# A change to a kernel

A Trainium2 kernel in raw Bass. Each change is traced through the code before it is run; then its result is given, and at the end why.

## The inputs

From the reference program:

~~~python
D_MODEL = 1024
BATCH = 1
SEQ = 1024
DEPTH = 2
N_EVEN = (DEPTH + 1) // 2
N_ODD = DEPTH // 2
POOL_WIDTH = D_MODEL // 2
POOL_WINDOWS = (2, 4, 8, 16)
POOL_GROUPS = len(POOL_WINDOWS)
POOL_GROUP_DIM = POOL_WIDTH // POOL_GROUPS
DIFF_WIDTH = D_MODEL // 2
DIFF_HEAD_DIM = 64
DIFF_HEADS = DIFF_WIDTH // (2 * DIFF_HEAD_DIM)
EVEN_INNER = POOL_WIDTH + DIFF_WIDTH
EVEN_IN_COLS = POOL_WIDTH + 3 * DIFF_WIDTH + EVEN_INNER
EVEN_SPLITS = (POOL_WIDTH, POOL_WIDTH + DIFF_WIDTH, POOL_WIDTH + 2 * DIFF_WIDTH, POOL_WIDTH + 3 * DIFF_WIDTH)
ATTN_BLOCK = 128
RET_HEADS = 8
RET_KEY_DIM = D_MODEL // RET_HEADS
RET_VAL_DIM = D_MODEL // RET_HEADS
RET_QK = RET_HEADS * RET_KEY_DIM
RET_INNER = RET_HEADS * RET_VAL_DIM
RET_IN_COLS = 2 * RET_QK + 2 * RET_INNER
RET_SPLITS = (RET_QK, 2 * RET_QK, 2 * RET_QK + RET_INNER)
RET_CHUNK = 128
EPS = 1e-6
kernel_name = "hybrid_pool_diffattn_retention_gated"
_drawn_inputs = setup_inputs
def setup_inputs(seed: int = 0) -> dict:
    key = jax.random.key(seed)
    ks = jax.random.split(key, 24)
    f32 = jnp.float32
    nrm = lambda k, shape, scale: jax.random.normal(k, shape, f32) * scale
    E, O = N_EVEN, N_ODD
    return {
        "x": jax.random.normal(ks[0], (BATCH, SEQ, D_MODEL), f32),
        "even_ln": 1.0 + nrm(ks[1], (E, D_MODEL), 0.05),
        "even_w_in": nrm(ks[2], (E, D_MODEL, EVEN_IN_COLS), D_MODEL ** -0.5),
        "even_pool_w": nrm(ks[3], (E, POOL_GROUPS, POOL_GROUP_DIM, POOL_GROUP_DIM), POOL_GROUP_DIM ** -0.5),
        "even_pool_scale": 1.0 + nrm(ks[4], (E, POOL_WIDTH), 0.1),
        "even_q_gain": 1.0 + nrm(ks[5], (E, DIFF_HEAD_DIM), 0.05),
        "even_k_gain": 1.0 + nrm(ks[6], (E, DIFF_HEAD_DIM), 0.05),
        "even_lam_q1": nrm(ks[7], (E, DIFF_HEAD_DIM), 0.1),
        "even_lam_k1": nrm(ks[8], (E, DIFF_HEAD_DIM), 0.1),
        "even_lam_q2": nrm(ks[9], (E, DIFF_HEAD_DIM), 0.1),
        "even_lam_k2": nrm(ks[10], (E, DIFF_HEAD_DIM), 0.1),
        "even_head_gain": 1.0 + nrm(ks[11], (E, 2 * DIFF_HEAD_DIM), 0.05),
        "even_w_out": nrm(ks[12], (E, EVEN_INNER, D_MODEL), EVEN_INNER ** -0.5),
        "odd_ln": 1.0 + nrm(ks[13], (O, D_MODEL), 0.05),
        "odd_w_in": nrm(ks[14], (O, D_MODEL, RET_IN_COLS), D_MODEL ** -0.5),
        "odd_norm_g": 1.0 + nrm(ks[15], (O, RET_INNER), 0.05),
        "odd_norm_b": nrm(ks[16], (O, RET_INNER), 0.02),
        "odd_w_out": nrm(ks[17], (O, RET_INNER, D_MODEL), RET_INNER ** -0.5),
    }
def setup_inputs(seed=0):
    import zlib
    import numpy as np
    out = dict(_drawn_inputs(seed))
    spreads = {}
    factors = {'even_q_gain': 3.042,
     'even_k_gain': 2.947,
     'even_lam_k1': 33.104,
     'even_lam_q2': 8.0,
     'even_lam_k2': 31.451,
     'even_head_gain': 2.743,
     'odd_norm_b': 6.076,
     'even_lam_q1': 8.0,
     'odd_norm_g': 2.935}
    for name, (base, spread) in spreads.items():
        noise = np.random.default_rng([zlib.crc32(name.encode()), seed]).standard_normal(out[name].shape)
        drawn = base * np.exp(spread * noise) if base else spread * noise
        out[name] = __import__('jax').numpy.asarray(drawn.astype(out[name].dtype))
    for name, factor in factors.items():
        out[name] = (out[name] * factor).astype(out[name].dtype)
    return out
~~~

## The kernel

This version passes the check below. Parts that the changes do not touch are left out, as marked.

~~~python
import concourse.bass as bass
from concourse import mybir
from contextlib import ExitStack
from functools import partial
import math
D = 1024
SEQ = 1024
P = 128
KT = D // P
NB = SEQ // P
HALF = 512
AH = 4
PG = 4
RH = 8
EPS = 1e-6
LAM_INIT = 0.8 - 0.6 * math.exp(0.0)
NEG = -1e30
OUT0 = 4 * AH + 2 * PG
IN1 = OUT0 + D // P
OUT1 = IN1 + 4 * RH
TILES = OUT1 + D // P
PHASE_TILE = (0, OUT0, IN1, OUT1)
K_ORDER = ([*range(KT)], [4, 5, 6, 7, 3, 2, 1, 0], [*range(KT)], [*range(KT)])
COLS = dict(g0=(0, 8), g1=(8, 8), pool_scale=(16, 4), q_gain=(20, 1), k_gain=(21, 1), head_gain=(22, 1),
            norm_g=(23, 8), norm_b=(31, 8), lam=(39, 256))
N_COLS = 295
CONST = dict(ident=(0, 128), causal=(128, 128), zeta=(256, 8), xi=(264, 8), decay=(272, 8),
             undecay=(280, 8), maps=(288, 2), ones=(290, 1), inv_count=(291, 64))
N_CONST = 355
WARM_UP = 4
Z_LAG = 3
def retention_tile(h, b):
    if h < Z_LAG:
        return 2 * IN1 + 6 * h + b - 2 if b >= 2 else None
    if h < RH:
        return 2 * IN1 + 6 * Z_LAG + 8 * (h - Z_LAG) + b
    return 2 * IN1 + 6 * Z_LAG + 8 * (RH - Z_LAG) + b if b < 2 * Z_LAG else None
def score_parts(b):
    keys = P * (b + 1)
    return [(c, min(HALF, keys - c)) for c in range(0, keys, HALF)]
def turn_parts(b):
    return [(k, min(4, b + 1 - k)) for k in range(0, b + 1, 4)]
def block_before(a, b, lag):
    n = NB * a + b - lag
    return (n // NB, n % NB) if 0 <= n < AH * NB else None
def numbered(keys):
    keys = list(keys)
    assert len(set(keys)) == len(keys)
    return {k: i + 1 for i, k in enumerate(keys)}
SCORES = numbered(("score", a, b, m, i) for a in range(AH) for b in range(NB) for m in range(2)
                  for i in range(len(score_parts(b))))
BLOCKS = numbered((a, b) for a in range(AH) for b in range(NB))
def turn_steps():
    for h in range(AH + 1):
        for b in range(NB):
            if block_before(h - 1, b, 1):
                a1, b1 = block_before(h - 1, b, 1)
                for i in range(len(turn_parts(b1))):
                    yield ("probs", a1, b1, i)
            if h == 0 and b == 3:
                yield ("stat", 0)
            if h == 0 and b == 4:
                yield from [("rms", 0, 0), ("rms", 0, 1)]
            if h >= 1 and b == 1:
                yield from [("v", h - 1, 0), ("v", h - 1, 1)]
            if b == 2 and h >= 2:
                yield from [("headout", h - 2, 0), ("headout", h - 2, 1)]
            if h < AH:
                if b == (4 if h else 5):
                    yield ("qstat", h)
                if b == 5:
                    yield ("kstat", h)
                if b == 6:
                    yield from [("qnorm", h, 0), ("qnorm", h, 1)]
                if b == 7:
                    yield from [("knorm", h, 0), ("knorm", h, 1)]
            if h == AH and b >= 3 and b % 2:
                yield from [("pool", (b - 3) // 2, 0), ("pool", (b - 3) // 2, 1)]
    for i in range(len(turn_parts(NB - 1))):
        yield ("probs", AH - 1, NB - 1, i)
    yield from [("pool", PG - 1, 0), ("pool", PG - 1, 1)]
    yield from [("headout", AH - 1, 0), ("headout", AH - 1, 1)]
    for h in range(RH + 1):
        for b in range(NB):
            if h == 0 and b == 4:
                yield ("stat", 1)
            if h == 0 and b == 5:
                yield from [("rms", 1, 0), ("rms", 1, 1)]
            if h >= 1 and b == 5:
                yield from [("ry", h - 1, 0), ("ry", h - 1, 1)]
            if b == 6 and h < RH:
                yield from [("rk", h, 0), ("rk", h, 1)]
            if b == 7 and h < RH:
                yield from [("rv", h, 0), ("rv", h, 1)]
TURN = numbered(turn_steps())
POWERS = numbered(
# ... lines 97 to 100 left out
WIDE = numbered([("zeros",), ("stat", 0)] + [(c, h) for h in range(AH) for c in "qk"] + [("stat", 1)])
GATES = numbered([("head", a) for a in range(AH)] + [("pool", i, f) for i in range(PG) for f in range(2)]
                 + [("ret", a) for a in range(RH - 1)] + [("ret", RH - 1, 0), ("ret", RH - 1, 1)])
RET_STEPS = ("scores0", "scores1", "add0", "add1", "out0", "out1")
def ret_step(a, name):
    return len(RET_STEPS) * a + RET_STEPS.index(name) + 1
def build_trunk(nc, xT, w_stream, cols_in, const_in, dist_in, pool_w_in, x1T, outT):
    fp32, f32r = mybir.dt.float32, mybir.dt.float32r
    ACT, ALU, AX = mybir.ActivationFunctionType, mybir.AluOpType, mybir.AxisListType
    with ExitStack() as ctx:
        def sb(name, shape, dt=fp32):
            return ctx.enter_context(nc.sbuf_tensor(name, shape, dt))
        def sem(name):
            return ctx.enter_context(nc.semaphore(name))
        x_hi = sb("x_hi", [P, KT, SEQ], f32r)
        x_lo = sb("x_lo", [P, KT, SEQ], f32r)
        state = sb("state", [P, KT, SEQ])
# ... lines 118 to 125 left out
        rms_sq = sb("rms_sq", [P, NB])
        squares = sb("squares", [P, SEQ])
        wide = sb("wide", [P, NB, P])
        qT = sb("qT", [P, 2, SEQ])
        kT = sb("kT", [P, 2, SEQ])
        vT = sb("vT", [P, SEQ])
        v = sb("v", [P, NB, P])
        alibi = sb("alibi", [P, SEQ])
# ... lines 134 to 158 left out
        def col(name, i=0, n=1):
            at, _ = COLS[name]
            return cols[:, at + i:at + i + n]
        def con(name, i=0, n=1):
            at, _ = CONST[name]
            return const[:, at + i:at + i + n]
        ident, causal = con("ident", 0, P), con("causal", 0, P)
        def chunks(ap):
            return ap.rearrange("p (n d) -> p n d", n=NB)
        r_qT, r_kT, r_v = qT[:, 0, :], kT[:, 0, :], v
        k_hat, r_state = chunks(probs[:, 0, 0, :]), chunks(probs[:, 0, 1, :])
        masked, y = chunks(probs[:, 1, 0, :]), chunks(probs[:, 1, 1, :])
        z_now = head_norm[:, :, :].rearrange("p n d -> p (n d)")
        z_last = head_out[:, :, :].rearrange("p n d -> p (n d)")
        residual = probs[:, 1].rearrange("p m (i s) -> p (m i) s", s=HALF)
        square_ring = probs[:, 0].rearrange("p m (i s) -> p (m i) s", s=HALF)
        u_raw, window_sum = (qT[:, 0, :], vT), (kT[:, 0, :], squares)
        pooled = head_norm[:, :, :].rearrange("p n d -> p (n d)")
        pool_gate = (qT[:, 0, :], vT)
        bank = [ctx.enter_context(nc.psum_tensor(f"bank{i}", [P, HALF], fp32)) for i in range(8)]
        ps_proj, ps_turn, ps_score, ps_out = bank[0:2], bank[2:4], bank[4:7], bank[7]
        ps_ret = dict(scores0=bank[4], scores1=bank[5], add0=bank[6], add1=bank[7], out0=bank[4], out1=bank[5])
# ... lines 181 to 202 left out
        s_first = sem("s_first")
# ... lines 204 to 206 left out
        s_exps = sem("s_exps")
        s_link = sem("s_link")
        s_sqh = sem("s_sqh")
        s_score = sem("s_score")
        s_biased = sem("s_biased")
        s_max = sem("s_max")
        s_exp = sem("s_exp")
# ... lines 214 to 217 left out
        s_pool = sem("s_pool")
# ... lines 219 to 223 left out
        def z_buffer(h, b):
            return z_last if b in (2, 3) else z_now
        def placed(t, f):
            return s_placed[f], t + 1
        def turned(key):
            n = TURN[key] - 1
            return s_turned[n % 2], n // 2 + 1
        def ready(phase, k, f):
            if phase == 0:
                return s_x[k][f], 16
            if phase == 1:
                return turned(("headout", k - PG, f)) if k >= PG else (s_mix0, 2 * (PG - 1 - k) + f + 1)
            if phase == 2:
                return placed(OUT0 + k, f)
            return s_mix, 2 * k + f + 1
        def half(f):
            return slice(f * HALF, (f + 1) * HALF)
        def tok(n):
            return slice(n * P, (n + 1) * P)
        block = ctx.enter_context(nc.Block())
        @block.sync
        def _(sp):
# ... lines 246 to 248 left out
            def load_weights(t):
                if t >= 2:
                    sp.wait_ge(s_wlo, t - 1)
                sp.dma_start(w_raw[:, t % 2], w_stream[t]).then_inc(s_raw[t % 2], 16)
# ... lines 253 to 258 left out
            for t in range(2, TILES + 4):
                if t < TILES:
                    load_weights(t)
                for layer, first, source in ((0, OUT0, xT_v), (1, OUT1, x1_v)):
# ... lines 263 to 274 left out
                    if 0 <= e < KT:
                        for f in range(2):
                            sp.wait_ge(*placed(first + e, f))
                            if layer:
                                sp.dma_start(out_v[:, e, half(f)], state[:, e, half(f)]).then_inc(s_out, 16)
                            else:
                                sp.dma_start(x1_v[:, e, half(f)], state[:, e, half(f)]).then_inc(s_x1, 16)
            sp.wait_ge(s_out, 16 * 2 * KT)
        @block.gpsimd
        def _(pool):
            nc.gpsimd.memset(minus_half[:], -0.5).then_inc(s_half, 1)
            pool.wait_ge(s_half, 1)
            def argument(key):
                if key[0] in ("head", "group"):
                    return s_powin, key[1] + 1 + (AH if key[0] == "group" else 0)
                return turned(key if key[0] == "stat" else (key[0] + "stat", key[1]))
            levels = [0]
            def windows(i):
                pool.wait_ge(*placed(OUT0 - 2 * PG + i, 1))
                if i:
                    pool.wait_ge(s_pool, i)
                for j in range(PG - i):
                    total, into, shift = window_sum[(j - 1) % 2] if j else u_raw[i % 2], window_sum[j % 2], 1 << j
                    nc.gpsimd.tensor_copy(into[:, 0:shift], total[:, 0:shift])
                    nc.gpsimd.tensor_tensor(into[:, shift:], total[:, shift:], total[:, 0:SEQ - shift],
                                            ALU.add).then_inc(s_level, 1)
                    levels[0] += 1
                    pool.wait_ge(s_level, levels[0])
            for key, i in POWERS.items():
                n = 16 if key[0] in ("q", "k") else NB
                pool.wait_ge(*argument(key))
                nc.gpsimd.tensor_tensor(pow_out[:, i % 2, 0:n], pow_in[:, 0:n], minus_half[:, 0:n],
                                        ALU.pow).then_inc(s_pow, 1)
# ... lines 308 to 311 left out
        def _(pe):
            def project(n, *steps):
                t, f = n // 2, n % 2
                if f == 0:
# ... lines 316 to 332 left out
            def turn_bank(key):
                n = TURN[key] - 1
                if n >= 2:
                    pe.wait_ge(s_turned[n % 2], n // 2)
                return ps_turn[n % 2]
            def turn4(key, source, *after):
                if after:
                    pe.wait_ge(*after)
                into = turn_bank(key)
                for i in range(4):
                    last = nc.tensor.transpose(into[:, tok(i)], source(i), ident)
                last.then_inc(s_turn, 1)
            def both_halves(name, *rest, source, after):
                return [partial(turn4, (name, *rest, f), lambda i, f=f: source(4 * f + i), *after) for f in range(2)]
            def turn_wide(name, *rest, column):
                return both_halves(name, *rest, source=lambda i: wide[:, i, :], after=(s_wide, WIDE[column]))
            def token_stats(layer):
                pe.wait_ge(s_acc, 2 * KT * (layer + 1))
                into = turn_bank(("stat", layer))
                for n in range(NB):
                    last = nc.tensor.matmul(into[:, n:n + 1], squares[:, tok(n)], con("ones"), start=True, stop=True)
                last.then_inc(s_turn, 1)
            def head_stats(name, h, squared):
                pe.wait_ge(s_sqh, squared)
                into = turn_bank((name, h))
                for n in range(NB):
                    last = nc.tensor.matmul(into[:, 2 * n:2 * n + 2], squares[:, tok(n)], con("maps", 0, 2),
                                            start=True, stop=True)
                last.then_inc(s_turn, 1)
            def scores(a, b):
                if b == 0:
                    pe.wait_ge(*turned(("knorm", a, 1)))
                for m in range(2):
                    rows = slice(64 * m, 64 * m + 64)
                    for i, (c, n) in enumerate(score_parts(b)):
                        step = SCORES["score", a, b, m, i]
                        if step > 3:
                            pe.wait_ge(s_biased, step - 3)
                        nc.tensor.matmul(ps_score[(step - 1) % 3][:, 0:n], qT[rows, a % 2, tok(b)],
                                         kT[rows, a % 2, c:c + n], start=True, stop=True).then_inc(s_score, 1)
            def turn_probs_part(a, b, i, k0, n):
                pe.wait_ge(s_comb, BLOCKS[a, b])
                into = turn_bank(("probs", a, b, i))
                for j in range(n):
                    last = nc.tensor.transpose(into[:, tok(j)], probs[:, b % 2, 0, tok(k0 + j)], ident)
                last.then_inc(s_turn, 1)
            def turn_probs(a, b):
                return [partial(turn_probs_part, a, b, i, k0, n) for i, (k0, n) in enumerate(turn_parts(b))]
            def values(a, b):
                if b == 0:
                    pe.wait_ge(*turned(("v", a, 0)))
                    pe.wait_ge(*turned(("v", a, 1)))
                pe.wait_ge(*turned(("probs", a, b, len(turn_parts(b)) - 1)))
                if BLOCKS[a, b] > 1:
                    pe.wait_ge(s_kept, BLOCKS[a, b] - 1)
                for k in range(b + 1):
                    last = nc.tensor.matmul(ps_out[:, 0:P], probsT[:, k, :], v[:, k, :],
                                            start=(k == 0), stop=(k == b))
                last.then_inc(s_av, 1)
            def turn_head_output(a):
                return both_halves("headout", a, source=lambda i: head_norm[:, i, :], after=(s_hnorm, a + 1))
            def pool_product(i, f):
                pe.wait_ge(s_pool, i + 1)
                nc.tensor.matmul(turn_bank(("pool", i, f))[:], pool_w[:, PG - 1 - i, :],
                                 pooled[:, half(f)], start=True, stop=True).then_inc(s_turn, 1)
            pe.wait_ge(s_wide, 1)
            for _ in range(WARM_UP):
                nc.tensor.matmul(ps_score[0][:], wide[:, 0, :], wide[:, 0:4, :], start=True, stop=True)
            for h in range(AH + 1):
                for b in range(NB):
                    if h == 0 and b == 2:
                        pe.wait_ge(s_small, 48)
                    if h >= 1 and b:
                        scores(h - 1, b)
                    if block_before(h - 1, b, 2):
                        values(*block_before(h - 1, b, 2))
                    steps = []
                    if h >= 1 and not b:
                        steps += [partial(scores, h - 1, b)]
                    if block_before(h - 1, b, 1):
                        steps += turn_probs(*block_before(h - 1, b, 1))
                    if h == 0 and b == 3:
                        steps += [partial(token_stats, 0)]
                    if h == 0 and b == 4:
                        steps += turn_wide("rms", 0, column=("stat", 0))
                    if h >= 1 and b == 1:
                        steps += both_halves("v", h - 1, source=lambda i: vT[:, tok(i)],
                                             after=placed(4 * h - 2, 1) if h >= 2 else (s_first, 3))
                    if h >= 2 and b == 2:
                        steps += turn_head_output(h - 2)
                    if h < AH and b == (4 if h else 5):
# ... lines 424 to 446 left out
            def outputs(a):
                for g in range(2):
                    pe.wait_ge(s_mask, 2 * a + g + 1)
                    pe.wait_ge(s_state, 2 * a + g + 1)
                    for n in range(4 * g, 4 * g + 4):
                        into = ps_ret[f"out{g}"][:, tok(n % 4)]
                        last = nc.tensor.matmul(into, masked[:, n, :], r_v[:, n, :], start=True, stop=(n == 0))
                        if n:
                            last = nc.tensor.matmul(into, r_qT[:, tok(n)], r_state[:, n - 1, :],
                                                    start=False, stop=True)
                    last.then_inc(s_ret, 1)
# ... lines 458 to 503 left out
        def _(act):
# ... lines 505 to 507 left out
            def weights_hi(t):
                if t < TILES:
                    act.wait_ge(s_raw[t % 2], 16 * (t // 2 + 1))
                    if t >= 2:
                        act.wait_ge(s_proj, 2 * (t - 1))
                    nc.scalar.copy(w_hi[:, t % 2], w_raw[:, t % 2]).then_inc(s_whi, 1)
            def split_hi(phase, f, tiles=range(KT)):
                if phase:
                    act.wait_ge(s_proj, 2 * PHASE_TILE[phase] - 1 + f)
                for i in tiles:
                    k = K_ORDER[phase][i]
                    act.wait_ge(*ready(phase, k, f))
                    if phase in (0, 2):
                        nc.scalar.activation(x_hi[:, k, half(f)], state[:, k, half(f)], ACT.Identity,
                                             scale=col("g0" if phase == 0 else "g1", k)).then_inc(s_xhi, 1)
                    else:
                        nc.scalar.copy(x_hi[:, k, half(f)], state[:, k, half(f)]).then_inc(s_xhi, 1)
            def token_square(n, layer, k, f):
                act.wait_ge(*ready(2 * layer, k, f))
                if n >= 4:
                    act.wait_ge(s_acc, n - 3)
                if n == 2 * KT:
                    act.wait_ge(s_turn, TURN["probs", AH - 1, NB - 2, 1])
                nc.scalar.activation(square_ring[:, n % 4, :], state[:, k, half(f)], ACT.Square).then_inc(s_sq, 1)
            def from_turn(key, n):
                act.wait_ge(s_turn, TURN[key])
                return ps_turn[(TURN[key] - 1) % 2][:, 0:n]
            def copy_turned(key, out):
                nc.scalar.copy(out, from_turn(key, out.free_size())).then_inc(turned(key)[0], 1)
            def scale_pooled(i):
                g = PG - 1 - i
                for f in range(2):
                    key = ("pool", i, f)
                    nc.scalar.activation(state[:, g, half(f)], from_turn(key, HALF), ACT.Identity,
                                         scale=col("pool_scale", g)).then_inc(turned(key)[0], 1)
            def copy_probs(a, b):
                if BLOCKS[a, b] > 1:
                    act.wait_ge(s_av, BLOCKS[a, b] - 1)
                for i, (k0, n) in enumerate(turn_parts(b)):
                    copy_turned(("probs", a, b, i), probsT[:, k0:k0 + n, :])
            def keep_values(a, b):
                act.wait_ge(s_av, BLOCKS[a, b])
                if b == 0:
                    if a >= 1:
                        act.wait_ge(s_hnorm, a)
                act.wait_ge(s_kept, BLOCKS[a, b] - 1) if BLOCKS[a, b] > 1 else None
                nc.scalar.activation(junk_act[:], ps_out[:, 0:P], ACT.Square, accum_out=head_sq[:, a % 2, b:b + 1])
                nc.scalar.copy(head_out[:, b, :], ps_out[:, 0:P]).then_inc(s_kept, 1)
            act.wait_ge(s_half, 1)
            nc.scalar.activation(junk_act[:, 0:16], minus_half[:], ACT.Identity)
# ... lines 558 to 561 left out
            for h in range(AH + 1):
                a = h - 1
                for b in range(NB):
                    if h >= 1 and b == 0:
                        act.wait_ge(*placed(4 * a + 3, 1))
                        nc.scalar.activation(state[:, PG + a, :], state[:, PG + a, :], ACT.Silu).then_inc(s_gate, 1)
                    if h >= 1:
                        act.wait_ge(s_max, BLOCKS[a, b])
                        for m in range(2):
                            here = probs[:, b % 2, m, 0:P * (b + 1)]
                            last = nc.scalar.activation(
                                here, here, ACT.Exp, bias=neg_max[:, b % 2, m:m + 1],
                                accum_out=row_sum1[:, b % 2:b % 2 + 1] if m else row_sum0[:, a % 2, b:b + 1])
                        last.then_inc(s_exp, 1)
                        if block_before(a, b, 2):
                            keep_values(*block_before(a, b, 2))
                    if b % 2 == 0:
                        weights_hi(4 * h + b // 2 + 1)
                    if h == 0 and b in (0, 2):
                        for n in range(4) if b == 0 else range(4, 2 * KT):
# ... lines 582 to 588 left out
                    if h < AH and b in ((3, 4) if h else (4, 5)):
                        i = b - 3 if h else b - 4
                        act.wait_ge(*placed(4 * h + i, 1) if h else (s_first, i + 1))
                        act.wait_ge(s_turn, TURN[("qstat", h) if i else ("kstat", h - 1) if h else ("stat", 0)])
                        nc.scalar.activation(squares[:], (kT if i else qT)[:, h % 2, :],
                                             ACT.Square).then_inc(s_sqh, 1)
                    if block_before(a, b, 1):
                        copy_probs(*block_before(a, b, 1))
                    if h == AH and b >= 3 and b % 2:
                        scale_pooled((b - 3) // 2)
                    if h >= 1 and b == 1:
                        if h >= 2:
                            act.wait_ge(s_av, BLOCKS[h - 2, NB - 1])
                        for f in range(2):
                            copy_turned(("v", a, f), v[:, 4 * f:4 * f + 4, :])
            for j in range(2 * PG):
                if j % 2 == 0:
                    weights_hi(OUT0 - PG + j // 2 + 1)
                if j < 2:
# ... lines 608 to 612 left out
                if j == 2 * PG - 1:
                    split_hi(1, 0)
                act.wait_ge(*placed(OUT0 - PG + j // 2, j % 2))
                gate = pool_gate[j // 2 % 2][:, half(j % 2)]
                nc.scalar.activation(gate, gate, ACT.Silu).then_inc(s_gate, 1)
# ... lines 618 to 677 left out
        def _(dve):
            links = [0]
            def link(ins):
                links[0] += 1
                ins.then_inc(s_link, 1)
                dve.wait_ge(s_link, links[0])
            def weights_lo(t):
                if t < TILES:
                    dve.wait_ge(s_whi, t + 1)
                    nc.vector.tensor_tensor(w_lo[:, t % 2], w_raw[:, t % 2], w_hi[:, t % 2].bitcast(fp32),
                                            ALU.subtract).then_inc(s_wlo, 1)
            def split_lo(phase, f, tiles=range(KT)):
                for i in tiles:
                    k = K_ORDER[phase][i]
                    dve.wait_ge(s_xhi, 2 * KT * phase + KT * f + i + 1)
                    x, hi, lo = state[:, k, half(f)], x_hi[:, k, half(f)].bitcast(fp32), x_lo[:, k, half(f)]
                    if phase in (0, 2):
                        nc.vector.scalar_tensor_tensor(lo, x, col("g0" if phase == 0 else "g1", k), hi,
                                                       ALU.mult, ALU.subtract).then_inc(s_xlo, 1)
                    else:
                        nc.vector.tensor_tensor(lo, x, hi, ALU.subtract).then_inc(s_xlo, 1)
            def add_square(n, k, f):
                dve.wait_ge(s_sq, n + 1)
                total, sq = squares[:, half(f)], square_ring[:, n % 4, :]
                if k == 0:
                    nc.vector.tensor_copy(total, sq).then_inc(s_acc, 1)
                else:
                    dve.wait_ge(s_acc, n)
                    nc.vector.tensor_tensor(total, total, sq, ALU.add).then_inc(s_acc, 1)
            def from_turn(key, n=HALF):
                dve.wait_ge(s_turn, TURN[key])
                return ps_turn[(TURN[key] - 1) % 2][:, 0:n]
            def pow_of(key, n):
                dve.wait_ge(s_pow, POWERS[key])
                return pow_out[:, POWERS[key] % 2, 0:n]
            def pow_slot(key, n):
                if POWERS[key] > 1:
                    dve.wait_ge(s_pow, POWERS[key] - 1)
                return pow_in[:, 0:n]
            def times_rms(n, out):
                dve.wait_ge(s_proj, n + 1)
                nc.vector.tensor_tensor(out, ps_proj[n % 2][:], rms[:, half(n % 2)], ALU.mult).then_inc(s_placed[n % 2], 1)
            def token_stats(layer):
                key = ("stat", layer)
                nc.vector.tensor_scalar(pow_slot(key, NB), from_turn(key, NB), 1.0 / D, EPS, ALU.mult,
                                        ALU.add).then_inc(turned(key)[0], 1)
                r = pow_of(key, NB)
                nc.vector.tensor_copy(rms_col[:], r)
                nc.vector.tensor_tensor(rms_sq[:], r, r, ALU.mult)
                if layer:
                    dve.wait_ge(s_turn, TURN["knorm", AH - 1, 1])
                nc.vector.tensor_copy(wide[:], r.unsqueeze(2).to_broadcast([P, NB, P])).then_inc(s_wide, 1)
            def head_stats(name, key):
                nc.vector.tensor_scalar(pow_slot(key, 16), from_turn(name, 16), 1.0 / 64, EPS, ALU.mult,
                                        ALU.add).then_inc(turned(name)[0], 1)
            def head_wide(key, used):
                dve.wait_ge(s_turn, TURN[used])
                nc.vector.tensor_copy(wide[:].rearrange("p n (m c) -> p (n m) c", m=2),
                                      pow_of(key, 16).unsqueeze(2).to_broadcast([P, 16, 64])).then_inc(s_wide, 1)
            def normalise(name, h, x, gain):
                for f in range(2):
                    key = (name, h, f)
                    here = x[:, h % 2, half(f)]
                    nc.vector.scalar_tensor_tensor(here, here, gain, from_turn(key), ALU.mult,
                                                   ALU.mult).then_inc(turned(key)[0], 1)
            def biased_scores(a, b):
                if b == 0:
                    if a:
                        dve.wait_ge(s_biased, SCORES["score", a - 1, NB - 1, 1, 1])
                    link(nc.vector.tensor_scalar(alibi[:], alibi[:], 0.25, None, ALU.mult))
                parts = score_parts(b)
                now = BLOCKS[a, b]
                if now > 2:
                    ab, bb = (a, b - 2) if b >= 2 else (a - 1, b + NB - 2)
                    dve.wait_ge(s_turn, TURN["probs", ab, bb, len(turn_parts(bb)) - 1])
                    dve.wait_ge(s_comb, now - 2)
                for m in range(2):
                    for i, (c, n) in enumerate(parts):
                        step = SCORES["score", a, b, m, i]
                        dve.wait_ge(s_score, step)
                        at = SEQ - P - P * b + c
                        nc.vector.tensor_tensor_reduce(
                            out=probs[:, b % 2, m, c:c + n], in0=ps_score[(step - 1) % 3][:, 0:n],
                            in1=alibi[:, at:at + n], scale=1.0, scalar=-3.0e38, op0=ALU.add, op1=ALU.max,
                            accum_out=row_max[:, b % 2, m, i:i + 1]).then_inc(s_biased, 1)
                dve.wait_ge(s_biased, step)
                nc.vector.tensor_reduce(neg_max[:, b % 2, :], row_max[:, b % 2, :, 0:len(parts)], axis=AX.X,
                                        op=ALU.max, negate=True).then_inc(s_max, 1)
            def combine(a, b):
                dve.wait_ge(s_exp, BLOCKS[a, b])
                s = b % 2
                link(nc.vector.reciprocal(ratio[:, s, 0:1], row_sum1[:, s:s + 1]))
                link(nc.vector.scalar_tensor_tensor(ratio[:, s, 1:2], row_sum0[:, a % 2, b:b + 1], ratio[:, s, 0:1],
                                                    neg_lam[:], ALU.mult, ALU.mult))
                keys = P * (b + 1)
                nc.vector.scalar_tensor_tensor(probs[:, s, 0, 0:keys], probs[:, s, 1, 0:keys], ratio[:, s, 1:2],
                                               probs[:, s, 0, 0:keys], ALU.mult, ALU.add).then_inc(s_comb, 1)
            def head_power(a):
                dve.wait_ge(s_kept, BLOCKS[a, NB - 1])
                total = row_sum0[:, a % 2, :]
                link(nc.vector.scalar_tensor_tensor(tiny[:, 0:NB], total, EPS, total, ALU.mult, ALU.mult))
                nc.vector.scalar_tensor_tensor(pow_slot(("head", a), NB), head_sq[:, a % 2, :], 1.0 / P, tiny[:, 0:NB],
                                               ALU.mult, ALU.add).then_inc(s_powin, 1)
            def head_normalise(a):
                f = pow_of(("head", a), NB)
                if a:
                    dve.wait_ge(s_turn, TURN[("pool", PG - 1, 1) if a == AH - 1 else ("headout", a - 1, 1)])
                nc.vector.tensor_tensor(head_norm[:], head_out[:], f.unsqueeze(2).to_broadcast([P, NB, P]),
                                        ALU.mult).then_inc(s_hnorm, 1)
            def head_gate(a):
                dve.wait_ge(s_gate, GATES["head", a])
                for f in range(2):
                    key, gate = ("headout", a, f), state[:, PG + a, half(f)]
                    nc.vector.scalar_tensor_tensor(gate, from_turn(key), head_gain[:], gate, ALU.mult,
                                                   ALU.mult).then_inc(turned(key)[0], 1)
            def pool_group(i):
                g = PG - 1 - i
                dve.wait_ge(s_level, sum(range(PG - i, PG + 1)))
                u, total, out, few = u_raw[i % 2], window_sum[g % 2], pooled, 16
                dve.wait_ge(s_turn, TURN[("pool", i - 1, 1) if i else ("headout", AH - 2, 1)])
                nc.vector.scalar_tensor_tensor(out[:, few:], total[:, few:], 1.0 / (2 << g), u[:, few:],
                                               ALU.mult, ALU.subtract)
                link(nc.vector.tensor_tensor(tiny[:], total[:, 0:few], con("inv_count", few * g, few), ALU.mult))
                nc.vector.tensor_tensor(out[:, 0:few], tiny[:], u[:, 0:few], ALU.subtract).then_inc(s_pool, 1)
                dve.wait_ge(s_pool, i + 1)
            def gate_pooled(i, f):
                dve.wait_ge(s_gate, GATES["pool", i, f])
                dve.wait_ge(*turned(("pool", i, f)))
                x = state[:, PG - 1 - i, half(f)]
                nc.vector.tensor_tensor(x, x, pool_gate[i % 2][:, half(f)], ALU.mult).then_inc(s_mix0, 1)
                dve.wait_ge(s_mix0, 2 * i + f + 1)
            def gate_output(i, b):
                dve.wait_ge(s_gate, GATES["ret", i])
                dve.wait_ge(*turned(("ry", i, 1)))
                for f in range(2):
                    x = state[:, i, half(f)]
                    nc.vector.tensor_tensor(x, x, z_buffer(RH, b)[:, half(f)], ALU.mult).then_inc(s_mix, 1)
            def gate_last(f):
                dve.wait_ge(s_gate, GATES["ret", RH - 1, f])
                dve.wait_ge(*turned(("ry", RH - 1, f)))
                x = state[:, RH - 1, half(f)]
                nc.vector.tensor_tensor(x, x, z_now[:, half(f)], ALU.mult).then_inc(s_mix, 1)
            def add_residual(n, layer):
                t, f = n // 2, n % 2
                d = t - (OUT1 if layer else OUT0)
                slot = 2 * (d % 2) + f
                dve.wait_ge(s_proj, n + 1)
                dve.wait_ge(s_res[slot], 16 * (4 * layer + d // 2 + 1))
                nc.vector.tensor_tensor(state[:, d, half(f)], ps_proj[f][:], residual[:, slot, :],
                                        ALU.add).then_inc(s_placed[f], 1)
# ... lines 828 to 832 left out
            for h in range(AH + 1):
                a = h - 1
                for b in range(NB):
                    if h >= 1:
                        biased_scores(a, b)
                    if b == 2 and a >= 1:
                        head_normalise(a - 1)
                    if h >= 1:
                        combine(a, b)
                    if b % 2 == 0:
                        weights_lo(4 * h + b // 2 + 1)
                    if h == AH:
                        into = u_raw[b // 2 % 2]
                    else:
                        into = (qT[:, h % 2, :], kT[:, h % 2, :], vT, state[:, PG + h, :])[b // 2]
                    if h == 0 and b < 6:
                        dve.wait_ge(s_proj, b + 1)
                        nc.vector.tensor_copy(into[:, half(b % 2)], ps_proj[b % 2][:]).then_inc(s_placed[b % 2], 1)
                        for n in (range(3), range(3, 8), range(8, 2 * KT))[b] if b < 3 else ():
                            add_square(n, n % KT, n // KT)
# ... lines 853 to 859 left out
                    if h == 0 and b == 4:
                        dve.wait_ge(*turned(("rms", 0, 1)))
                    if h == 0 and b in (4, 5):
                        for i, x in ((0, qT[:, 0, :]), (1, kT[:, 0, :])) if b == 4 else ((2, vT[:]),):
                            dve.wait_ge(*placed(i, 1))
                            nc.vector.tensor_tensor(x, x, rms[:], ALU.mult).then_inc(s_first, 1)
                    if h == 0 and b == 4:
                        for m in range(2):
# ... lines 868 to 884 left out
                    if h < AH:
# ... lines 886 to 891 left out
                            normalise("qnorm", h, qT, q_gain[:])
                            head_wide(("k", h), ("qnorm", h, 1))
                        if b == 7:
                            normalise("knorm", h, kT, col("k_gain"))
            for j in range(2 * PG):
                if j == 2:
                    head_normalise(AH - 1)
                if j % 2 == 0:
# ... lines 900 to 1010 left out
    def put(name, value):
        at, n = CONST[name]
        const[:, at:at + n] = value
# ... lines 1014 to 1026 left out
def kernel(x, even_ln, even_w_in, even_pool_w, even_pool_scale, even_q_gain, even_k_gain,
# ... lines 1028 to 1032 left out
    def column_tiles(w, starts):
        w4 = np.asarray(w[0]).reshape(KT, P, -1)
        return [np.ascontiguousarray(w4[:, :, c:c + P].transpose(1, 0, 2)) for c in starts]
# ... lines 1036 to 1048 left out
    def by_partition(a):
        return np.asarray(a[0]).reshape(-1, P).T
# ... lines 1051 to 1061 left out
    args = [nc.dram_tensor(f"in_{name}", a.shape, fp32, kind="ExternalInput").ap() for name, a in arrays.items()]
    x1T = nc.dram_tensor("x1T_dram", (D, SEQ), fp32, kind="Internal").ap()
    outT = nc.dram_tensor("outT_dram", (D, SEQ), fp32, kind="ExternalOutput").ap()
# ... lines 1065 to 1068 left out
~~~

## The check

Each version is built for the chip and then run in the instruction-level simulator with its race detector on. The run must end, and the outputs must be finite and agree with the reference within bounds. A version can fail by a data race, a semaphore race, a deadlock, NaN or inf, wrong values, a read of memory that it has not written, or a refusal by the build. The simulator fills memory that was never written with NaN and refuses most reads of bytes that still belong to an earlier tile.

## Change 1, to the kernel above

~~~diff
--- before.py
+++ after.py
@@ -27,6 +27,7 @@
 CONST = dict(ident=(0, 128), causal=(128, 128), zeta=(256, 8), xi=(264, 8), decay=(272, 8),
              undecay=(280, 8), maps=(288, 2), ones=(290, 1), inv_count=(291, 64))
 N_CONST = 355
+MIN_COLUMNS = 256
 WARM_UP = 4
 Z_LAG = 3
 def retention_tile(h, b):
@@ -49,10 +50,13 @@
     return {k: i + 1 for i, k in enumerate(keys)}
 SCORES = numbered(("score", a, b, m, i) for a in range(AH) for b in range(NB) for m in range(2)
                   for i in range(len(score_parts(b))))
+SPLITS = numbered((a, x, f) for a in range(AH) for f in range(2) for x in "qk")
 BLOCKS = numbered((a, b) for a in range(AH) for b in range(NB))
 def turn_steps():
     for h in range(AH + 1):
         for b in range(NB):
+            if h >= 1 and b == 1:
+                yield from [("v", h - 1, 0), ("v", h - 1, 1)]
             if block_before(h - 1, b, 1):
                 a1, b1 = block_before(h - 1, b, 1)
                 for i in range(len(turn_parts(b1))):
@@ -61,8 +65,6 @@
                 yield ("stat", 0)
             if h == 0 and b == 4:
                 yield from [("rms", 0, 0), ("rms", 0, 1)]
-            if h >= 1 and b == 1:
-                yield from [("v", h - 1, 0), ("v", h - 1, 1)]
             if b == 2 and h >= 2:
                 yield from [("headout", h - 2, 0), ("headout", h - 2, 1)]
             if h < AH:
@@ -126,8 +128,11 @@
         rms_sq = sb("rms_sq", [P, NB])
         squares = sb("squares", [P, SEQ])
         wide = sb("wide", [P, NB, P])
-        qT = sb("qT", [P, 2, SEQ])
-        kT = sb("kT", [P, 2, SEQ])
+        qT = sb("qT", [P, SEQ])
+        kT = sb("kT", [P, SEQ])
+        q_split = sb("q_split", [P, 2, SEQ], f32r)
+        k_twice = sb("k_twice", [P, 2, SEQ], f32r)
+        k_low = sb("k_low", [P, SEQ], f32r)
         vT = sb("vT", [P, SEQ])
         v = sb("v", [P, NB, P])
         alibi = sb("alibi", [P, SEQ])
@@ -165,16 +170,16 @@
         ident, causal = con("ident", 0, P), con("causal", 0, P)
         def chunks(ap):
             return ap.rearrange("p (n d) -> p n d", n=NB)
-        r_qT, r_kT, r_v = qT[:, 0, :], kT[:, 0, :], v
+        r_qT, r_kT, r_v = qT, kT, v
         k_hat, r_state = chunks(probs[:, 0, 0, :]), chunks(probs[:, 0, 1, :])
         masked, y = chunks(probs[:, 1, 0, :]), chunks(probs[:, 1, 1, :])
         z_now = head_norm[:, :, :].rearrange("p n d -> p (n d)")
         z_last = head_out[:, :, :].rearrange("p n d -> p (n d)")
         residual = probs[:, 1].rearrange("p m (i s) -> p (m i) s", s=HALF)
         square_ring = probs[:, 0].rearrange("p m (i s) -> p (m i) s", s=HALF)
-        u_raw, window_sum = (qT[:, 0, :], vT), (kT[:, 0, :], squares)
+        u_raw, window_sum = (qT, vT), (kT, squares)
         pooled = head_norm[:, :, :].rearrange("p n d -> p (n d)")
-        pool_gate = (qT[:, 0, :], vT)
+        pool_gate = (qT, vT)
         bank = [ctx.enter_context(nc.psum_tensor(f"bank{i}", [P, HALF], fp32)) for i in range(8)]
         ps_proj, ps_turn, ps_score, ps_out = bank[0:2], bank[2:4], bank[4:7], bank[7]
         ps_ret = dict(scores0=bank[4], scores1=bank[5], add0=bank[6], add1=bank[7], out0=bank[4], out1=bank[5])
@@ -207,6 +212,8 @@
         s_exps = sem("s_exps")
         s_link = sem("s_link")
         s_sqh = sem("s_sqh")
+        s_shi = sem("s_shi")
+        s_slo = sem("s_slo")
         s_score = sem("s_score")
         s_biased = sem("s_biased")
         s_max = sem("s_max")
@@ -291,8 +298,7 @@
             levels = [0]
             def windows(i):
                 pool.wait_ge(*placed(OUT0 - 2 * PG + i, 1))
-                if i:
-                    pool.wait_ge(s_pool, i)
+                pool.wait_ge(*(s_pool, i) if i else (s_slo, SPLITS[AH - 1, "k", 1]))
                 for j in range(PG - i):
                     total, into, shift = window_sum[(j - 1) % 2] if j else u_raw[i % 2], window_sum[j % 2], 1 << j
                     nc.gpsimd.tensor_copy(into[:, 0:shift], total[:, 0:shift])
@@ -361,15 +367,20 @@
                 last.then_inc(s_turn, 1)
             def scores(a, b):
                 if b == 0:
-                    pe.wait_ge(*turned(("knorm", a, 1)))
+                    pe.wait_ge(s_slo, SPLITS[a, "k", 0])
+                if b == NB // 2:
+                    pe.wait_ge(s_slo, SPLITS[a, "k", 1])
                 for m in range(2):
                     rows = slice(64 * m, 64 * m + 64)
                     for i, (c, n) in enumerate(score_parts(b)):
                         step = SCORES["score", a, b, m, i]
                         if step > 3:
                             pe.wait_ge(s_biased, step - 3)
-                        nc.tensor.matmul(ps_score[(step - 1) % 3][:, 0:n], qT[rows, a % 2, tok(b)],
-                                         kT[rows, a % 2, c:c + n], start=True, stop=True).then_inc(s_score, 1)
+                        n = max(n, MIN_COLUMNS)
+                        into = ps_score[(step - 1) % 3][:, 0:n]
+                        nc.tensor.matmul(into, q_split[:, m, tok(b)], k_twice[:, m, c:c + n], start=True, stop=False)
+                        nc.tensor.matmul(into, q_split[rows, m, tok(b)], k_low[rows, c:c + n],
+                                         start=False, stop=True).then_inc(s_score, 1)
             def turn_probs_part(a, b, i, k0, n):
                 pe.wait_ge(s_comb, BLOCKS[a, b])
                 into = turn_bank(("probs", a, b, i))
@@ -407,17 +418,17 @@
                     if block_before(h - 1, b, 2):
                         values(*block_before(h - 1, b, 2))
                     steps = []
-                    if h >= 1 and not b:
-                        steps += [partial(scores, h - 1, b)]
+                    if h >= 1 and b == 1:
+                        steps += both_halves("v", h - 1, source=lambda i: vT[:, tok(i)],
+                                             after=placed(4 * h - 2, 1) if h >= 2 else (s_first, 3))
                     if block_before(h - 1, b, 1):
                         steps += turn_probs(*block_before(h - 1, b, 1))
+                    if h >= 1 and b == 0:
+                        steps += [partial(scores, h - 1, 0)]
                     if h == 0 and b == 3:
                         steps += [partial(token_stats, 0)]
                     if h == 0 and b == 4:
                         steps += turn_wide("rms", 0, column=("stat", 0))
-                    if h >= 1 and b == 1:
-                        steps += both_halves("v", h - 1, source=lambda i: vT[:, tok(i)],
-                                             after=placed(4 * h - 2, 1) if h >= 2 else (s_first, 3))
                     if h >= 2 and b == 2:
                         steps += turn_head_output(h - 2)
                     if h < AH and b == (4 if h else 5):
@@ -534,6 +545,19 @@
                 return ps_turn[(TURN[key] - 1) % 2][:, 0:n]
             def copy_turned(key, out):
                 nc.scalar.copy(out, from_turn(key, out.free_size())).then_inc(turned(key)[0], 1)
+            def split_qk_hi(a, x, f):
+                if a:
+                    act.wait_ge(s_score, SCORES["score", a - 1, NB - 1, 1, 1])
+                act.wait_ge(*turned((x + "norm", a, f)))
+                for m in range(2):
+                    rows = slice(64 * m, 64 * m + 64)
+                    others = slice(64 - 64 * m, 128 - 64 * m)
+                    if x == "q":
+                        last = nc.scalar.copy(q_split[rows, m, half(f)], qT[rows, half(f)])
+                    else:
+                        nc.scalar.copy(k_twice[rows, m, half(f)], kT[rows, half(f)])
+                        last = nc.scalar.copy(k_twice[others, m, half(f)], kT[rows, half(f)])
+                last.then_inc(s_shi, 1)
             def scale_pooled(i):
                 g = PG - 1 - i
                 for f in range(2):
@@ -565,6 +589,9 @@
                     if h >= 1 and b == 0:
                         act.wait_ge(*placed(4 * a + 3, 1))
                         nc.scalar.activation(state[:, PG + a, :], state[:, PG + a, :], ACT.Silu).then_inc(s_gate, 1)
+                    if h >= 1 and b == 0:
+                        split_qk_hi(a, "q", 1)
+                        split_qk_hi(a, "k", 1)
                     if h >= 1:
                         act.wait_ge(s_max, BLOCKS[a, b])
                         for m in range(2):
@@ -575,6 +602,8 @@
                         last.then_inc(s_exp, 1)
                         if block_before(a, b, 2):
                             keep_values(*block_before(a, b, 2))
+                    if h < AH and b == 7:
+                        split_qk_hi(h, "q", 0)
                     if b % 2 == 0:
                         weights_hi(4 * h + b // 2 + 1)
                     if h == 0 and b in (0, 2):
@@ -590,17 +619,19 @@
                         i = b - 3 if h else b - 4
                         act.wait_ge(*placed(4 * h + i, 1) if h else (s_first, i + 1))
                         act.wait_ge(s_turn, TURN[("qstat", h) if i else ("kstat", h - 1) if h else ("stat", 0)])
-                        nc.scalar.activation(squares[:], (kT if i else qT)[:, h % 2, :],
+                        nc.scalar.activation(squares[:], (kT if i else qT)[:],
                                              ACT.Square).then_inc(s_sqh, 1)
-                    if block_before(a, b, 1):
-                        copy_probs(*block_before(a, b, 1))
-                    if h == AH and b >= 3 and b % 2:
-                        scale_pooled((b - 3) // 2)
                     if h >= 1 and b == 1:
                         if h >= 2:
                             act.wait_ge(s_av, BLOCKS[h - 2, NB - 1])
                         for f in range(2):
                             copy_turned(("v", a, f), v[:, 4 * f:4 * f + 4, :])
+                    if block_before(a, b, 1):
+                        copy_probs(*block_before(a, b, 1))
+                    if h == AH and b >= 3 and b % 2:
+                        scale_pooled((b - 3) // 2)
+                    if h < AH and b == 7:
+                        split_qk_hi(h, "k", 0)
             for j in range(2 * PG):
                 if j % 2 == 0:
                     weights_hi(OUT0 - PG + j // 2 + 1)
@@ -737,9 +768,21 @@
             def normalise(name, h, x, gain):
                 for f in range(2):
                     key = (name, h, f)
-                    here = x[:, h % 2, half(f)]
+                    here = x[:, half(f)]
                     nc.vector.scalar_tensor_tensor(here, here, gain, from_turn(key), ALU.mult,
                                                    ALU.mult).then_inc(turned(key)[0], 1)
+            def split_qk_lo(a, x, f):
+                dve.wait_ge(s_shi, SPLITS[a, x, f])
+                for m in range(2):
+                    rows = slice(64 * m, 64 * m + 64)
+                    others = slice(64 - 64 * m, 128 - 64 * m)
+                    if x == "q":
+                        last = nc.vector.tensor_tensor(q_split[others, m, half(f)], qT[rows, half(f)],
+                                                       q_split[rows, m, half(f)].bitcast(fp32), ALU.subtract)
+                    else:
+                        last = nc.vector.tensor_tensor(k_low[rows, half(f)], kT[rows, half(f)],
+                                                       k_twice[rows, m, half(f)].bitcast(fp32), ALU.subtract)
+                last.then_inc(s_slo, 1)
             def biased_scores(a, b):
                 if b == 0:
                     if a:
@@ -833,6 +876,9 @@
             for h in range(AH + 1):
                 a = h - 1
                 for b in range(NB):
+                    if h >= 1 and b == 0:
+                        split_qk_lo(a, "q", 1)
+                        split_qk_lo(a, "k", 1)
                     if h >= 1:
                         biased_scores(a, b)
                     if b == 2 and a >= 1:
@@ -844,7 +890,9 @@
                     if h == AH:
                         into = u_raw[b // 2 % 2]
                     else:
-                        into = (qT[:, h % 2, :], kT[:, h % 2, :], vT, state[:, PG + h, :])[b // 2]
+                        into = (qT, kT, vT, state[:, PG + h, :])[b // 2]
+                    if 1 <= h < AH and b < 4 or h == AH and b < 2:
+                        dve.wait_ge(s_slo, SPLITS[a, "qk"[b // 2], b % 2])
                     if h == 0 and b < 6:
                         dve.wait_ge(s_proj, b + 1)
                         nc.vector.tensor_copy(into[:, half(b % 2)], ps_proj[b % 2][:]).then_inc(s_placed[b % 2], 1)
@@ -860,7 +908,7 @@
                     if h == 0 and b == 4:
                         dve.wait_ge(*turned(("rms", 0, 1)))
                     if h == 0 and b in (4, 5):
-                        for i, x in ((0, qT[:, 0, :]), (1, kT[:, 0, :])) if b == 4 else ((2, vT[:]),):
+                        for i, x in ((0, qT[:]), (1, kT[:])) if b == 4 else ((2, vT[:]),):
                             dve.wait_ge(*placed(i, 1))
                             nc.vector.tensor_tensor(x, x, rms[:], ALU.mult).then_inc(s_first, 1)
                     if h == 0 and b == 4:
@@ -892,7 +940,9 @@
                             normalise("qnorm", h, qT, q_gain[:])
                             head_wide(("k", h), ("qnorm", h, 1))
                         if b == 7:
+                            split_qk_lo(h, "q", 0)
                             normalise("knorm", h, kT, col("k_gain"))
+                            split_qk_lo(h, "k", 0)
             for j in range(2 * PG):
                 if j == 2:
                     head_normalise(AH - 1)
~~~

### Trace

1. The hunks, in order.
- `MIN_COLUMNS = 256`, and a numbering `SPLITS` over (head, f, x).
- `turn_steps` yields the two "v" turns before "probs" at b = 1.
- `qT` and `kT` shrink from two slots to one. `q_split`, `k_twice` (both [P, 2, SEQ]) and `k_low` ([P, SEQ]) are added as f32r. The aliases lose their `[:, 0, :]`.
- Semaphores `s_shi` and `s_slo`.
- `windows(0)` waits on `s_slo`.
- `scores` uses two matmuls per step, with new waits.
- PE moves the v turns before probs, and `scores(h-1, 0)` after probs.
- ACT gains `split_qk_hi` at b = 7 and b = 0, and its v copy moves before `copy_probs`.
- DVE gains `split_qk_lo` and a wait before rewriting `qT` and `kT`.

2. Numbering. `for a … for f … for x in "qk"` gives (a,q,0) = 4a+1, (a,k,0) = 4a+2, (a,q,1) = 4a+3, (a,k,1) = 4a+4. ACT issues q0 and k0 at h = a, b = 7, then q1 and k1 at h = a+1, b = 0. DVE issues the same order. Each semaphore has one incrementing engine, one increment per call, ending at 16. A wait on `(a,k,0)` therefore covers q0 as well.

3. Turn order. At b = 1, PE's steps are v0, v1, probs(h-1,0), and ACT copies in that order. `turn_steps` yields the same: v before probs, headout still at b = 2. At b = 0, moving `scores` past probs changes no turn, because scores does not use `ps_turn`. Bank parity follows `TURN` in all users.

4. Algebra of the split. For m = 0, rows 0:64 of `q_split[:, 0]` hold q_hi and rows 64:128 hold q_lo, because the DVE output is `q_split[others, m, …]`. `k_twice[:, 0]` holds k_hi of rows 0:64 in both halves. The K=128 matmul gives q_hi·k_hi + q_lo·k_hi, and the second gives q_hi·k_low over `rows`. For m = 1, `others` is 0:64 and the same holds. Only q_lo·k_lo is lost, a second-order term.

5. Is every column read by the widened matmul written? At b = 0, n = 128 becomes 256, columns 0:256, inside half 0. At b = 3, 0:512. At b = 4 the parts are (0,512) and (512,128→256), so columns 512:768, half 1. PE waits `SPLITS[a, "k", 1]` exactly at b = NB // 2 = 4, where `tok(4)` also enters half 1 of q. At b = 7 the parts end at 1024. The output stays within one bank of 512 columns, and DVE reads only the original n. No unwritten byte is read.

6. PSUM accumulation. The first matmul has `start=True, stop=False`, the second `start=False, stop=True`, over the same `into`. The Trainium skill's PSUM page says that a matmul without the first flag adds where the bits are set; the first matmul sets them over the same columns and all 128 output partitions. `s_score` is incremented only by the second, so the counts stay one per step. The bank's old reader is covered by `s_biased` ≥ step-3 before the first matmul. The skill's TensorE page says matmuls complete in program order, so the increment covers both reads.

7. Operand legality. DVE's `qT[rows]` and `q_split[rows]` start in the same quadrant, 0 or 64, as do `kT[rows]` and `k_twice[rows]`. The skill's VectorE hang rule concerns two inputs in different quadrants, which is absent. Outputs at the other 64 partitions begin at quadrant boundaries. ACT copies fp32 into f32r, and DVE subtracts into f32r, matching the `x_hi`/`x_lo` forms. The K=64 f32r matmul has both operands starting at partition 0 or 64.

8. Can ACT overwrite split buffers while head a-1 is still scored? For head a = h, ACT at b = 7 waits `SCORES["score", a-1, 7, 1, 1]`, the last score of the preceding head. It has already waited `s_max` of BLOCKS[h-1, 7], which implies those scores. DVE's writes to `q_split[others]` and `k_low` follow `s_shi`, hence the same wait. The half-1 writes at the next b = 0 come later still.

9. Does the single `qT`/`kT` slot lose data? At h = 1, `times_rms` writes `qT` half 0 at b = 0, after `s_slo` ≥ 1; half 1 at b = 1 after ≥ 3; `kT` at b = 2, 3 after ≥ 2 and ≥ 4. Each `s_slo` follows `s_shi`, so ACT's reads are covered too. At h = 4, b = 0, 1 the target is `u_raw[0] = qT`, covered by `h == AH and b < 2`. `kT` is then written by GpSimd's `windows(0)`, which waits `s_slo` ≥ 16. The call `*(s_pool, i) if i else (…)` unpacks the whole conditional. Later uses treat qT and kT as slot 0 was treated.

10. Normalised data before the split: `split_qk_hi` waits `turned((x + "norm", a, f))`, incremented by `normalise`. DVE's own reads of those rows follow through `s_shi`, so its same-engine read after write is ordered. PE reads ACT-written `k_twice` through `s_slo`, which DVE signals after `s_shi`.

11. Deadlock at h ≥ 1, b = 7? DVE stops in `split_qk_lo(h, "q", 0)` for ACT's q0. ACT reaches it after exp(7) and `keep_values(a, 5)`. PE's values(a,5) follows scores(a,7), which needs only biased scores already issued by DVE. ACT's q0 needs qnorm from DVE's b = 6. ACT then copies probs(a,6), whose `s_comb` came at b = 6; PE turns knorm; DVE normalises; ACT does k0; DVE does the low part. The chain is acyclic.

12. Deadlock at h ≥ 2, b = 0? DVE waits for ACT's q1 and k1, which need `placed(4a+3,1)` and knorm from DVE's previous b = 7. PE runs values(h-2,6) and turns probs(h-2,7), whose two banks were freed by DVE's knorm reads, then scores(h-1,0) after `s_slo` ≥ 4a+2. ACT's later copy is not needed before scores. At b = 1, values(h-2,7) precedes the v turns, so ACT's `s_av` wait before copying v is met, and probs(a,0) follows. At h = 1 there is no earlier block and no probs step.

13. The moved v turn and the next write of `vT` at b = 4: `biased_scores` at b = 2 waits for the probs(a,0) turn, which now follows both v turns. That orders the `vT` read before its rewrite.

14. Space. Old q/k was 16 KiB per partition; new is 4+4+8+8+4 = 28 KiB, growth 12,288 bytes. Summing the visible large shapes with inferred ones (x_hi, x_lo, state 98,304; three weight pairs 24,576; rms, squares, wide, vT, v, alibi 24,576; probs 16,384; probsT, head_norm, head_out 12,288; pool_w 2,048; cols and const 2,600; q/k 28,672) gives 209,448 bytes against about 212,992. About 3.4 KB remains for small tensors whose allocations are left out, so the total cannot be closed; `_constants`, `kernel` and `project` bodies are likewise partly unseen.

15. Forecast: no printed line yields a race, a cycle or a wrong term. The riskiest new access is the rewriting of single-slot `qT`/`kT`, closed by `dve.wait_ge(s_slo, SPLITS[a, "qk"[b // 2], b % 2])` and GpSimd's wait for `SPLITS[AH - 1, "k", 1]`. The remaining doubt is the space total. A pass is expected.

Verdict before the run: it passes the check (chance of passing: 80 in 100).

### Result

The version passed the check.

## Why change 1 passed

A near version deadlocked:

~~~text
DeadlockException: Deadlock detected!
simulate(): machine quiescent with 39 timeline(s) still parked — deadlock:
  core 0 I-351: parked on SemWait { wait: SyncWait { sync_type: semaphore, id: 137, ant_name: Some("s_turned1"), wait_mode: sem_ge_imm, wait_value: Some(8), wait_reg: None }, receive_overhead_ns: 35 }
  core 0 I-6052: parked on SemWait { wait: SyncWait { sync_type: semaphore, id: 154, ant_name: Some("s_max"), wait_mode: sem_ge_imm, wait_value: Some(1), wait_reg: None }, receive_overhead_ns: 8 }
[cut]
~~~

From that version to this one:

~~~diff
--- before.py
+++ after.py
@@ -590,4 +590,7 @@
                         act.wait_ge(*placed(4 * a + 3, 1))
                         nc.scalar.activation(state[:, PG + a, :], state[:, PG + a, :], ACT.Silu).then_inc(s_gate, 1)
+                    if h >= 1 and b == 0:
+                        split_qk_hi(a, "q", 1)
+                        split_qk_hi(a, "k", 1)
                     if h >= 1:
                         act.wait_ge(s_max, BLOCKS[a, b])
@@ -602,6 +605,4 @@
                     if h < AH and b == 7:
                         split_qk_hi(h, "q", 0)
-                    if h >= 1 and b == 0:
-                        split_qk_hi(a, "q", 1)
                     if b % 2 == 0:
                         weights_hi(4 * h + b // 2 + 1)
@@ -632,6 +633,4 @@
                     if h < AH and b == 7:
                         split_qk_hi(h, "k", 0)
-                    if h >= 1 and b == 1:
-                        split_qk_hi(a, "k", 1)
             for j in range(2 * PG):
                 if j % 2 == 0:
@@ -878,12 +877,9 @@
                 a = h - 1
                 for b in range(NB):
-                    if h < AH and b == 7:
-                        split_qk_lo(h, "q", 0)
                     if h >= 1 and b == 0:
                         split_qk_lo(a, "q", 1)
+                        split_qk_lo(a, "k", 1)
                     if h >= 1:
                         biased_scores(a, b)
-                    if h >= 1 and b == 1:
-                        split_qk_lo(a, "k", 1)
                     if b == 2 and a >= 1:
                         head_normalise(a - 1)
@@ -945,4 +941,5 @@
                             head_wide(("k", h), ("qnorm", h, 1))
                         if b == 7:
+                            split_qk_lo(h, "q", 0)
                             normalise("knorm", h, kT, col("k_gain"))
                             split_qk_lo(h, "k", 0)
~~~

The place that could most easily have locked up is h = 1, b = 0. DVE runs `split_qk_lo(a, "q", 1)` before `biased_scores(a, b)`, so it waits for `s_shi` to reach `SPLITS[0, "q", 1]` = 3. It cannot give the first `s_max` until that wait ends. ACT therefore has to issue `split_qk_hi(a, "q", 1)` before `act.wait_ge(s_max, BLOCKS[a, b])`, and this version does. Before that wait ACT needs only `placed(4 * a + 3, 1)`, the normalised halves and earlier scores, none of which needs this block's `s_max`.

The near version also had DVE's `split_qk_lo(a, "q", 1)` before `biased_scores(a, b)`, but put ACT's q split after the exps. ACT waited for `s_max` ≥ `BLOCKS[0, 0]` = 1, and DVE waited for the third `s_shi` behind it. Instruction I-6052, parked on `s_max` with value 1, is the ACT side of that cycle. The DVE side is cut from the message, so it is likely rather than shown. I-351, on `s_turned1` ≥ 8, is likely a follower: `("qstat", 1)` is turn 16, whose release gives that value, and GpSimd waits for it.

The deciding rule comes from the code: each engine's own stream stops at a wait, so a producer placed after a wait for a signal that its consumer gives only after waiting for that producer's result never runs.

On a chip. No chip run of this version is shown, and a pass in the simulator leaves that open.

The trace in hindsight. The forecast was right. Step 12 decided it: it lists what ACT's q1 and k1 need at b = 0, and `s_max` is not among them. Step 15 named the `qT`/`kT` rewrite as the riskiest access; the near run failed elsewhere, in the order of ACT's q split and its `s_max` wait.

Step 13 is false in "the next write of `vT` at b = 4": at h = 4, `u_raw[b // 2 % 2]` is `vT` at b = 2. `biased_scores` precedes that write, so the closing line still holds.

Step 14 says "about 3.4 KB remains"; about 212,800 − 209,448 is about 3,400 bytes. It rested on inferred, left-out allocations. The pass settles its space doubt for this build and step 11's and 12's deadlock questions.

To carry over. When work on one engine must precede a second engine's next signal, check in the first iteration that the first engine issues it before its own wait for that signal.
